# A change to a kernel

A Trainium2 kernel in raw Bass. Each change is traced through the code before it is run; then its result is given, and at the end why.

## The inputs

From the reference program:

~~~python
D_MODEL = 1024
BATCH = 1
SEQ = 1024
DEPTH = 2
N_A = DEPTH // 2
N_B = DEPTH - N_A
D_RNN = D_MODEL
LRU_BLOCK_W = 256
LRU_BLOCKS = D_RNN // LRU_BLOCK_W
CONV_W = 4
LRU_C = 8.0
N_HEADS = 16
HEAD_DIM = D_MODEL // N_HEADS
Q_BLOCK = 128
D_FF = ((8 * D_MODEL + 3 * 256 - 1) // (3 * 256)) * 256
EPS = 1e-6
kernel_name = "hawk_fox_yoco_hybrid"
_drawn_inputs = setup_inputs
def setup_inputs(seed: int = 0) -> dict:
    key = jax.random.key(seed)
    ks = jax.random.split(key, 20)
    f32 = jnp.float32
    nrm = lambda k, shape, fan_in: jax.random.normal(k, shape, f32) * (fan_in ** -0.5)
    gain = lambda k, shape: 1.0 + 0.01 * jax.random.normal(k, shape, f32)
    x = jax.random.normal(ks[0], (BATCH, SEQ, D_MODEL), f32)
    norm_mix = gain(ks[1], (DEPTH, D_MODEL))
    norm_ffn = gain(ks[2], (DEPTH, D_MODEL))
    w_ffn_in = nrm(ks[3], (DEPTH, D_MODEL, 2 * D_FF), D_MODEL)
    w_ffn_out = nrm(ks[4], (DEPTH, D_FF, D_MODEL), D_FF)
    w_rec_in = nrm(ks[5], (N_A, D_MODEL, 2 * D_RNN), D_MODEL)
    conv_w = nrm(ks[6], (N_A, CONV_W, D_RNN), CONV_W)
    conv_b = 0.01 * jax.random.normal(ks[7], (N_A, D_RNN), f32)
    w_lru_gates = nrm(ks[8], (N_A, LRU_BLOCKS, LRU_BLOCK_W, 2 * LRU_BLOCK_W), LRU_BLOCK_W)
    b_lru_gates = 0.01 * jax.random.normal(ks[9], (N_A, LRU_BLOCKS, 2 * LRU_BLOCK_W), f32)
    u = jax.random.uniform(ks[10], (N_A, D_RNN), f32, 0.9, 0.999)
    s = u ** (1.0 / LRU_C)
    lru_param = jnp.log(s) - jnp.log1p(-s)
    w_rec_out = nrm(ks[11], (N_A, D_RNN, D_MODEL), D_RNN)
    norm_kv = gain(ks[12], (D_MODEL,))
    w_kvf = nrm(ks[13], (D_MODEL, 2 * D_MODEL + N_HEADS), D_MODEL)
    b_forget = jnp.linspace(1.0, 5.0, N_HEADS, dtype=f32) + 0.1 * jax.random.normal(ks[14], (N_HEADS,), f32)
    w_q = nrm(ks[15], (N_B, D_MODEL, D_MODEL), D_MODEL)
    w_o = nrm(ks[16], (N_B, D_MODEL, D_MODEL), D_MODEL)
    norm_final = gain(ks[17], (D_MODEL,))
    return {"x": x, "norm_mix": norm_mix, "norm_ffn": norm_ffn, "w_ffn_in": w_ffn_in,
            "w_ffn_out": w_ffn_out, "w_rec_in": w_rec_in, "conv_w": conv_w, "conv_b": conv_b,
            "w_lru_gates": w_lru_gates, "b_lru_gates": b_lru_gates, "lru_param": lru_param,
            "w_rec_out": w_rec_out, "norm_kv": norm_kv, "w_kvf": w_kvf, "b_forget": b_forget,
            "w_q": w_q, "w_o": w_o, "norm_final": norm_final}
def setup_inputs(seed=0):
    import zlib
    import numpy as np
    out = dict(_drawn_inputs(seed))
    spreads = {}
    factors = {'norm_mix': 8.0,
     'norm_ffn': 17.058,
     'b_lru_gates': 8.0,
     'norm_kv': 101.22,
     'norm_final': 189.783,
     'conv_b': 3.266}
    for name, (base, spread) in spreads.items():
        noise = np.random.default_rng([zlib.crc32(name.encode()), seed]).standard_normal(out[name].shape)
        drawn = base * np.exp(spread * noise) if base else spread * noise
        out[name] = __import__('jax').numpy.asarray(drawn.astype(out[name].dtype))
    for name, factor in factors.items():
        out[name] = (out[name] * factor).astype(out[name].dtype)
    return out
~~~

## The kernel

This version passes the check below. Parts that the changes do not touch are left out, as marked.

~~~python
import concourse.bass as bass
from concourse import mybir
from contextlib import ExitStack
F32 = mybir.dt.float32
F32R = mybir.dt.float32r
BF16 = mybir.dt.bfloat16
ALU = mybir.AluOpType
ACT = mybir.ActivationFunctionType
AX = mybir.AxisListType
P = 128
BANK = 512
EPS = 1e-6
# ... lines 13 to 15 left out
class Turns:
# ... lines 17 to 19 left out
    def plan(self, name, order, iters=1, first=0, stride=1):
        assert all(order.count(s) % stride == 0 for s in order)
        self.segments[name] = (list(self.total), order, first, stride)
        for s in order:
            self.total[s] += iters
        return self
    def use(self, name, j, i=0):
        base, order, first, stride = self.segments[name]
        s = order[j]
        per = order.count(s) // stride
        return s, i * per + (base[s] - first * per + order[:j].count(s) + 1)
# ... lines 31 to 54 left out
def hawk_fox_yoco(nc, x, norm_mix, norm_ffn, w_ffn_in, w_ffn_out, w_rec_in, conv_w, conv_b,
                  w_lru_gates, b_lru_gates, lru_param, w_rec_out, norm_kv, w_kvf, b_forget,
                  w_q, w_o, norm_final, out):
    S, D = x.shape[1], x.shape[2]
    KT = D // P
    FF = w_ffn_out.shape[1]
    GROUPS = FF // (2 * P)
    BLOCKS, LW = w_lru_gates.shape[1], w_lru_gates.shape[2]
# ... lines 63 to 68 left out
    UNITS = 2 * RANGES
    assert KT == 8 and S == 2 * BANK and LW == 2 * P and HD == 64 and FF % (2 * P) == 0
    V_MIX, V_FFN, V_KV, V_FINAL = 0, 2 * KT, 4 * KT, 5 * KT
    V_CONVB, V_LRU, V_CONVW, V_GATEB = 6 * KT, 7 * KT, 8 * KT, (8 + TAPS) * KT
# ... lines 73 to 79 stand in the diff
        pieces.plan(f"ffn{f}E", [1, 2])
        if f == 0:
            pieces.plan("forget", [3])
            pieces.plan("attA", [0, 1, 0, 0, 0]).plan("attL", [1, 0, 1, 1, 0, 1, 0, 0], (PAIRS - 2) // 2, 1, 2)
            pieces.plan("attZ", [1, 0]).plan("attE", [1])
# ... lines 85 to 91 stand in the diff
        if f == 0:
            tiles.plan("forget", [3])
            tiles.plan("att", [1, 0] * QB + [2], PAIRS).plan("attE", OUT_STAT)
    tiles.plan("final", [0, 1, 2, 3] * 2)
    IN_FFN = [4 * BLOCKS, 4 * (BLOCKS + GROUPS)]
    OUT_FFN, OUT_ATT = [8 * BLOCKS, 8 * (BLOCKS + GROUPS + 1)], 8 * (BLOCKS + GROUPS)
    STAT = {"start": 0, "recE": 1, "ffn0E": 2, "attE": 3, "ffn1E": 4}
    LRU_STEPS, FORGET_STEPS = 16, 10
    T_PAIR = RANGES * (RANGES + 1)
    with ExitStack() as life:
# ... lines 102 to 143 left out
        tmp = [sb(f"tmp{b}", [P, S], F32) for b in range(4)]
        with ExitStack() as load:
            vrow = sb("vrow", [V_ALL, P], F32, load)
            xin = sb("xin", [P, QB, D], F32, load)
        with ExitStack() as rec:
            gelu = sb("gelu", [P, 2, S], F32, rec)
            ch = sb("ch", [P, 2, S], F32R, rec)
            cl = sb("cl", [P, 2, S], F32R, rec)
            yh = sb("yh", [P, 2, S], F32R, rec)
            yl = sb("yl", [P, 2, S], F32R, rec)
# ... lines 154 to 172 left out
        in_filled = sem("in_filled")
        gates_filled = sem("gates_filled")
# ... lines 175 to 178 left out
        out_filled = sem("out_filled")
# ... lines 180 to 193 left out
        y_ready = sem("y_ready")
        yh_ready = sem("yh_ready")
        yl_ready = sem("yl_ready")
# ... lines 197 to 233 left out
        def rec_piece(j, first):
            if j < 2:
                return cols(w_rec_in[0], first + (D + j * P))
            return cols(w_rec_in[0], first + (j - 2) * P)
        def rec_out_piece(j, first):
            return rows(w_rec_out[0], first, j * BANK, BANK)
# ... lines 240 to 248 left out
        def sq(seg, k):
            if seg == "attE":
                return (kv_tmp, q_tmp)[k % 2][:, :]
            return tmp[k % 2][:, :]
        GAIN = {"rec": V_MIX, "ffn0": V_FFN, "ffn1": V_FFN + KT, "K": V_KV, "V": V_KV, "Q": V_MIX + KT}
        def rec_free(j, b):
            first = isinstance(b, int) and b == 1
# ... lines 256 to 261 stand in the diff
                    (in_filled, g * 4 + (i0 + 1)), (out_filled, g * 8 + (o0 - 4)), (out_filled, g * 8 + o0)][j]
        def att_free(kind, i):
            return {"V": (w_filled, i * 16 - 16), "O": (kq_filled, i * 4 + 4),
                    "K": (v_filled, i * 2 + 2), "Q": (kq_filled, i * 4 + 6)}[kind]
        FFN_START = [
            [(out_filled, 8 * (BLOCKS - 1)), (out_filled, 8 * BLOCKS - 4), (out_filled, 8 * BLOCKS),
             (in_filled, IN_FFN[0] + 1)],
# ... lines 269 to 275 stand in the diff
                return {"V": pieces.use("attA", 2), "K": pieces.use("attA", 3), "Q": pieces.use("attA", 4),
                        "nextV": pieces.use("attL", 0, 1)}
            if loop is None:
# ... lines 279 to 282 left out
                    "nextV": pieces.use("attL", *nxt)}
        def mean_of(seg):
            if seg == "ffn1E":
# ... lines 286 to 292 stand in the diff
            return tiles.use("att", 2 * u + half, i)
        def f_before(i):
            return i * 22 - 12 if not isinstance(i, int) or i > 0 else 4
# ... lines 296 to 308 left out
        def _(sp):
            def load(use, src, k=KT, wait=True):
                slot, n = use
                if wait:
                    sp.wait_ge(lo_ready[slot], n - 1)
                dst = raw[slot][:, :] if k == 1 else raw[slot][:, :].rearrange("p (k n) -> p k n", k=k)
                sp.dma_start(dst, src).then_inc(loaded[slot], 16)
            for b in range(QB):
                sp.dma_start(xin[:, b, :], x[0, b * P:(b + 1) * P, :]).then_inc(x_loaded, 16)
            for first, v in ((V_MIX, norm_mix.rearrange("l (k p) -> (l k) p", p=P)),
# ... lines 319 to 324 left out
                             (V_GATEB, b_lru_gates[0].rearrange("b (m p) -> (b m) p", p=P))):
                sp.dma_start(vrow[first:first + v.shape[0], :], v).then_inc(vec_loaded, 16)
            sp.dma_start(bforget[:, :], b_forget.rearrange("(h a) -> h a", a=1)).then_inc(bforget_loaded, 16)
# ... lines 328 to 334 stand in the diff
                    if j == 1:
                        sp.wait_ge(lo_ready[slot], n - 1)
                    load(pieces.use("recL", j, b), rec_piece(j, first), wait=(j != 2))
                for j in range(2):
                    load(pieces.use("recL", 3 + j, b), rec_out_piece(j, first - LW), 2)
# ... lines 340 to 347 stand in the diff
                        sp.wait_ge(out_filled, OUT_FFN[1])
                    load(pieces.use(f"ffn{f}A", j), ffn_piece(f, kind, 0))
                with sp.Fori(1, GROUPS) as g:
                    for j, kind in enumerate(("G0", "O0", "O1", "U0", "G1", "U1")):
                        is_out = kind[0] == "O"
                        load(pieces.use(f"ffn{f}L", j, g), ffn_piece(f, kind, g - 1 if is_out else g),
                             2 if is_out else KT)
                for j, kind in enumerate(("O0", "O1")):
                    load(pieces.use(f"ffn{f}E", j), ffn_piece(f, kind, GROUPS - 1), 2)
            load_ffn(0)
            slot, n = pieces.use("forget", 0)
            sp.wait_ge(forget_dve, 1)
            sp.dma_start(raw[slot][:, :].rearrange("p (k n) -> p k n", k=KT)[:, :, 0:HEADS],
                         w_kvf[:, 2 * D:].rearrange("(k p) n -> p k n", p=P)).then_inc(loaded[slot], 16)
            for j, (kind, i) in enumerate((("K", 0), ("Q", 0), ("V", 0), ("K", 1), ("Q", 1))):
                load(pieces.use("attA", j), att_piece(kind, i))
            with sp.Fori(1, PAIRS - 2, 2) as i:
                for d in range(2):
                    for j, (kind, ahead) in enumerate((("V", 0), ("O", -1), ("K", 1), ("Q", 1))):
                        load(pieces.use("attL", 4 * d + j, i), att_piece(kind, i + (d + ahead)),
                             1 if kind == "O" else KT)
            load(pieces.use("attZ", 0), att_piece("V", PAIRS - 1))
            load(pieces.use("attZ", 1), att_piece("O", PAIRS - 2), 1)
            load(pieces.use("attE", 0), att_piece("O", PAIRS - 1), 1)
            load_ffn(1)
            for b in range(QB):
                for j in range(2):
                    sp.wait_ge(rows_ready[j], b + 1)
                sp.dma_start(out[0, b * P:(b + 1) * P, :], tmp[b % 4][:, :]).then_inc(rows_stored[b % 4], 16)
            for b in range(4):
                sp.wait_ge(rows_stored[b], 16 * (QB // 4))
        @block.gpsimd
        def _(pool):
# ... lines 381 to 396 left out
            with pool.Fori(0, PAIRS) as i:
# ... lines 398 to 400 left out
        def _(pe):
# ... lines 402 to 417 left out
            def in_tile(piece, tile):
                slot, n = piece
                acc = claim(tile)
                pe.wait_ge(lo_ready[slot], n)
                split_product(acc, [(*stationary(slot, k, 0, P), xh[:, k, :], xl[:, k, :])
                                    for k in range(KT)]).then_inc(in_filled, 1)
            def out_tiles(piece, tile_uses, hi, lo):
                slot, n = piece
                for m, tile in enumerate(tile_uses):
                    acc = claim(tile)
                    if m == 0:
                        pe.wait_ge(lo_ready[slot], n)
                    split_product(acc, [(*stationary(slot, k, m, BANK), hi[:, k, :], lo[:, k, :])
                                        for k in range(2)]).then_inc(out_filled, 1)
# ... lines 432 to 452 left out
            def out_epilogue(seg, piece_seg, hi, lo):
                def tile_of(m):
# ... lines 455 to 457 left out
                    split_product(acc, [(*stationary(slot, k, m % 4, BANK), hi[:, k, :], lo[:, k, :])
                                        for k in range(2)]).then_inc(out_filled, 1)
# ... lines 460 to 472 left out
            def rec_gates(seg, b, first):
                slot, n = pieces.use("gates", 0, b)
                pe.wait_ge(lo_ready[slot], n)
                pe.wait_ge(cl_ready, 2 * b + 2)
                for j, m in enumerate((2, 0, 3, 1)):
                    acc = claim(tiles.use(seg, first + j, b))
                    split_product(acc, [(*stationary(slot, k, m, BANK), ch[:, k, :], cl[:, k, :])
                                        for k in range(2)]).then_inc(gates_filled, 1)
# ... lines 481 to 487 stand in the diff
                for j in range(2):
                    out_tiles(pieces.use("recL", 3 + j, b),
# ... lines 490 to 495 stand in the diff
                def step(seg, j, t, g):
                    in_tile(pieces.use(seg, j, g), tiles.use(seg, t, g))
                for j in range(4):
                    step(f"ffn{f}A", j, j, 0)
                with pe.Fori(1, GROUPS) as g:
# ... lines 501 to 503 left out
                    for j in range(2):
                        out_tiles(pieces.use(seg, 1 + j, g),
# ... lines 506 to 626 left out
            def wo_tile(piece, tile, m):
# ... lines 628 to 630 left out
                split_product(acc, [(wh[slot][:, m * P:(m + 1) * P], wl[slot][:, m * P:(m + 1) * P],
                                     oh[:, :], ol[:, :])]).then_inc(out_filled, 1)
# ... lines 633 to 662 left out
        def _(act):
            def split_hi(use, free, gain=None, k0=0, k1=KT):
                slot, n = use
                if k0 == 0:
                    act.wait_ge(loaded[slot], n * 16)
                    if free is not None:
                        act.wait_ge(*free)
                if gain is None:
                    act.activation(wh[slot][:, :], raw[slot][:, :], ACT.Copy).then_inc(hi_ready[slot], 1)
                    return
                for k in range(k0, k1):
                    last = act.activation(wh[slot][:, k * P:(k + 1) * P], raw[slot][:, k * P:(k + 1) * P],
                                          ACT.Copy, scale=vec[:, gain + k:gain + k + 1])
                if k1 == KT:
                    last.then_inc(hi_ready[slot], 1)
            def halves_of_resid(seg, k):
                slot, t = tiles.use(seg, k)
                act.wait_ge(drained[slot], t)
                if seg != "ffn1E":
                    act.activation(xh[:, k, :], resid[:, k, :], ACT.Copy).then_inc(xh_ready, 1)
# ... lines 683 to 692 left out
            for j in range(2):
                split_hi(pieces.use("recA", j), None, GAIN["rec"])
            root("start")
            def conv_high(b, t):
                act.wait_ge(conv_ready, b * 2 + (t + 1))
                act.activation(ch[:, t, :], tmp[1 + 2 * t][:, :], ACT.Copy).then_inc(ch_ready, 1)
            def gate_gelu(seg, b, t):
                slot, n = tiles.use(seg, gate_tile(seg, t), b)
                act.wait_ge(drained[slot], n)
                act.activation(gelu[:, t, :], gelu[:, t, :], ACT.Gelu_apprx_tanh).then_inc(gelu_ready, 1)
            def lru_gates(seg, first, b, t):
                bias = V_GATEB
                r_slot, _ = tiles.use(seg, first + 2 * t, b)
# ... lines 706 to 713 stand in the diff
                               bias=vec[:, bass.ds(b * 4 + (bias + 2 + t), 1)]).then_inc(drained[r_slot], 1)
                act.wait_ge(gates_filled, b * 4 + (2 * t + 2))
                act.activation(tmp[2][:, :], ps[i_slot][:, :], ACT.Sigmoid,
                               bias=vec[:, bass.ds(b * 4 + (bias + t), 1)]).then_inc(drained[i_slot], 1)
                act.wait_ge(drained[r_slot], tiles.use(seg, first + 2 * t, b)[1])
                act.activation(tmp[1][:, :], tmp[0][:, :], ACT.Tanh,
                               scale=lru[:, 0, bass.ds(b * 2 + t, 1)]).then_inc(lru_act, 1)
                act.wait_ge(lru_act, b * 6 + (3 * t + 1))
                act.activation(tmp[0][:, :], tmp[0][:, :], ACT.Exp,
                               scale=lru[:, 1, bass.ds(b * 2 + t, 1)]).then_inc(lru_act, 1)
# ... lines 724 to 730 stand in the diff
            act.activation(lru[:, 1, :], lru[:, 0, :], ACT.Exp).then_inc(lru_step, 1)
            act.wait_ge(lru_step, 3)
            act.activation(lru[:, 3, :], lru[:, 2, :], ACT.Ln).then_inc(lru_step, 1)
            conv_high(0, 0)
# ... lines 735 to 769 stand in the diff
                    halves_of_resid(seg, k)
                    if k == 4:
                        nexts[1]()
                root(seg)
            def ffn(f):
                g = GAIN[f"ffn{f}"]
                seg0, seg = f"ffn{f}A", f"ffn{f}L"
                def silu(sg, tile, grp, t):
                    slot, n = tiles.use(sg, tile, grp)
                    act.wait_ge(drained[slot], n)
                    act.activation(tmp[t][:, :], tmp[t][:, :], ACT.Silu).then_inc(silu_ready, 1)
                def h_high(grp, t):
                    act.wait_ge(h_ready, grp * 2 + (2 * f * GROUPS + t + 1))
                    act.activation(hh[:, t, :], tmp[2 + t][:, :], ACT.Copy).then_inc(hh_ready, 1)
                split_hi(pieces.use(seg0, 2), FFN_START[f][2], g)
                silu(seg0, 0, 0, 0)
                split_hi(pieces.use(seg0, 3), FFN_START[f][3], g)
                h_high(0, 0)
                split_hi(pieces.use(seg, 0, 1), ffn_free(f, 0, 1), g)
                silu(seg0, 2, 0, 1)
                split_hi(pieces.use(seg, 1, 1), ffn_free(f, 1, 1))
                h_high(0, 1)
                def body(grp, last):
                    split_hi(pieces.use(seg, 2, grp), ffn_free(f, 2, grp))
                    silu(seg, 0, grp, 0)
                    split_hi(pieces.use(seg, 3, grp), ffn_free(f, 3, grp), g)
                    split_hi(pieces.use(seg, 4, grp), ffn_free(f, 4, grp), g)
                    split_hi(pieces.use(seg, 5, grp), ffn_free(f, 5, grp), g)
                    h_high(grp, 0)
                    if last:
                        split_hi(pieces.use(f"ffn{f}E", 0), FFN_END[f][0])
                    else:
                        split_hi(pieces.use(seg, 0, grp + 1), ffn_free(f, 0, grp + 1), g)
                    silu(seg, 10, grp, 1)
                    if last:
                        split_hi(pieces.use(f"ffn{f}E", 1), FFN_END[f][1])
                    else:
                        split_hi(pieces.use(seg, 1, grp + 1), ffn_free(f, 1, grp + 1))
                    h_high(grp, 1)
                with act.Fori(1, GROUPS - 1) as grp:
                    body(grp, False)
                body(GROUPS - 1, True)
            epilogue("recE", [lambda: split_hi(pieces.use("ffn0A", 0), FFN_START[0][0], GAIN["ffn0"]),
                              lambda: split_hi(pieces.use("ffn0A", 1), FFN_START[0][1], GAIN["ffn0"])])
            ffn(0)
            epilogue("ffn0E", [lambda: split_hi(pieces.use("forget", 0), (gates_filled, 4 * BLOCKS), V_KV),
                               lambda: split_hi(pieces.use("attA", 0), ATT_START[0], V_KV)])
            split_hi(pieces.use("attA", 1), ATT_START[1], GAIN["Q"])
# ... lines 818 to 823 left out
            split_hi(pieces.use("attA", 2), (kq_filled, 2), V_KV)
            def high_k(i, drains):
# ... lines 826 to 832 left out
                for j in range(2):
                    mine, other = slice(j * HD, (j + 1) * HD), slice((1 - j) * HD, (2 - j) * HD)
                    act.activation(kh[other, j, :], kh[mine, j, :].bitcast(F32), ACT.Copy).then_inc(kdup_ready, 1)
            high_k(0, 2)
            act.wait_ge(forget_dve, FORGET_STEPS)
            act.activation(c2[0:HEADS, :], o_tmp[0:HEADS, :], ACT.Copy).then_inc(c_ready, 1)
            def high_q(i, drains):
                act.wait_ge(f_drained, drains)
                for j in range(2):
                    mine = slice(j * HD, (j + 1) * HD)
                    act.activation(qs[mine, j, :], q_tmp[mine, :], ACT.Copy).then_inc(qh_ready, 1)
                for j in range(2):
                    mine, other = slice(j * HD, (j + 1) * HD), slice((1 - j) * HD, (2 - j) * HD)
                    act.wait_ge(kl_ready, i * 2 + (j + 1))
                    act.activation(kl[other, j, :], kl[mine, j, :].bitcast(F32), ACT.Copy).then_inc(kdup_ready, 1)
            def high_o(i):
                act.wait_ge(o_added, i * UNITS + UNITS)
                act.activation(oh[:, :], o_tmp[:, :], ACT.Copy).then_inc(oh_ready, 1)
# ... lines 851 to 858 left out
            def pair(i, uses, with_w=True, with_p=True, static=False):
# ... lines 860 to 863 left out
                for u, step in pair_steps(False, False):
                    m = int(step[1]) if len(step) > 1 else 0
                    if step == "X":
# ... lines 867 to 870 left out
                        act.activation(vs[:, 1, :, 0, :], src[:, 1], ACT.Copy).then_inc(vh_ready, 1)
                    elif step[0] == "S":
                        exponentials(i, u + 1, m)
                    elif step[0] == "T":
# ... lines 875 to 879 left out
                        act.activation(pth[t % 2][:, 0:width], t_ps[t % 2][:, 0:width], ACT.Copy).then_inc(pth_ready, 1)
                    elif step == "O":
# ... lines 882 to 884 left out
                        act.activation(o_low[(u - 1) % 2][:, :], o_ps[HD:P, :], ACT.Copy).then_inc(o_low_ready, 1)
# ... lines 886 to 915 left out
        def _(dve):
            def split_lo(use, gain=None, k0=0, k1=KT):
                slot, n = use
                if k0 == 0:
                    dve.wait_ge(hi_ready[slot], n)
                if gain is None:
                    dve.tensor_tensor(wl[slot][:, :], raw[slot][:, :], wh[slot][:, :].bitcast(F32),
                                      ALU.subtract).then_inc(lo_ready[slot], 1)
                    return
                for k in range(k0, k1):
                    c = slice(k * P, (k + 1) * P)
                    last = dve.scalar_tensor_tensor(out=wl[slot][:, c], in0=raw[slot][:, c],
                                                    scalar=vec[:, gain + k:gain + k + 1],
                                                    in1=wh[slot][:, c].bitcast(F32), op0=ALU.mult, op1=ALU.subtract)
                if k1 == KT:
                    last.then_inc(lo_ready[slot], 1)
# ... lines 932 to 935 left out
            def mean_square(seg):
# ... lines 937 to 939 left out
                dve.tensor_scalar(mean, total, 1.0 / D, EPS, ALU.mult, ALU.add).then_inc(drained[slot], 1)
# ... lines 941 to 944 left out
            def scaled(dst, tile, filled, count):
                slot, n = tile
                dve.wait_ge(filled, count)
                dve.tensor_tensor(dst, ps[slot][:, :], rstd[:, :], ALU.mult).then_inc(drained[slot], 1)
            def add_tile(tile, m, count):
                slot, _ = tile
                dve.wait_ge(out_filled, count)
                dve.tensor_tensor(resid[:, m, :], ps[slot][:, :], resid[:, m, :], ALU.add).then_inc(drained[slot], 1)
# ... lines 953 to 964 left out
            for j in range(2):
                split_lo(pieces.use("recA", j), g)
# ... lines 967 to 970 left out
            def conv_in(seg, b, t):
                scaled(tmp[2 * t][:, :], tiles.use(seg, t, b), in_filled, b * 4 + (t + 1))
            def conv(seg, b, t):
                r, acc = tmp[2 * t], tmp[2 * t + 1]
                dve.wait_ge(*conv_scaled(seg, b, t))
                tap = lambda k: vec[:, bass.ds(b * 2 + (V_CONVW + (TAPS - 1 - k) * KT + t), 1)]
                dve.tensor_scalar(acc[:, :], r[:, :], tap(0), vec[:, bass.ds(b * 2 + (V_CONVB + t), 1)],
                                  ALU.mult, ALU.add).then_inc(conv_step, 1)
                for k in range(1, TAPS):
                    dve.wait_ge(conv_step, b * (2 * (TAPS - 1)) + (t * (TAPS - 1) + k))
                    dve.scalar_tensor_tensor(out=acc[:, k:], in0=r[:, :S - k], scalar=tap(k), in1=acc[:, k:],
                                             op0=ALU.mult, op1=ALU.add).then_inc(
                                                 conv_step if k < TAPS - 1 else conv_ready, 1)
            def conv_low(b, t):
# ... lines 985 to 991 stand in the diff
                                  ALU.add).then_inc(lru_dve, 1)
                i_slot, i_n = tiles.use(seg, first + 2 * t + 1, b)
# ... lines 994 to 999 stand in the diff
                have(3)
                dve.tensor_tensor(tmp[1][:, :], tmp[1][:, :], tmp[3][:, :], ALU.mult).then_inc(lru_dve, 1)
                have(4)
                dve.tensor_tensor_scan(tmp[2][:, :], tmp[0][:, :], tmp[1][:, :], 0.0,
# ... lines 1004 to 1031 stand in the diff
                conv_in("recL", b, 0)
                dve.wait_ge(yl_ready, b * 2)
                conv_in("recL", b, 1)
                gate_scaled("recL", b, 0)
                add(0)
                conv("recL", b, 0)
                add(1, 2)
                conv_low(b, 0)
                conv("recL", b, 1)
                add(3, 4)
                split_lo(pieces.use("recL", 5, b), g)
                add(5)
                conv_low(b, 1)
                add(6)
# ... lines 1046 to 1052 stand in the diff
                                     op1=ALU.min).then_inc(lru_step, 1)
            dve.wait_ge(lru_step, 2)
            steps = [2]
            def lru_next(ins, more=1):
# ... lines 1057 to 1064 left out
            lru_next(dve.tensor_tensor(lru[:, 3, :], lru[:, 3, :], lru[:, 1, :], ALU.mult))
            lru_next(dve.tensor_tensor(lru[:, 3, :], lru[:, 3, :], lru[:, 4, :], ALU.mult))
            lru_next(dve.tensor_tensor(lru[:, 5, :], lru[:, 5, :], lru[:, 1, :], ALU.mult))
            lru_next(dve.tensor_tensor(lru[:, 3, :], lru[:, 3, :], lru[:, 5, :], ALU.add))
            lru_next(dve.tensor_scalar(lru[:, 2, :], lp, -1.0, 0.0, ALU.mult, ALU.max))
            lru_next(dve.tensor_tensor(lru[:, 3, :], lru[:, 3, :], lru[:, 2, :], ALU.add))
            lru_next(dve.tensor_scalar(lru[:, 0, :], lru[:, 3, :], LRU_C / 2, None, ALU.mult))
            lru_next(dve.tensor_scalar(lru[:, 1, :], lru[:, 3, :], -LRU_C, None, ALU.mult))
            assert steps[0] == LRU_STEPS, steps
            conv_in("recA", 0, 0)
            conv("recA", 0, 0)
            split_lo(pieces.use("recA", 3), g)
            conv_low(0, 0)
            split_lo(pieces.use("gates", 0, 0))
            conv_in("recA", 0, 1)
            conv("recA", 0, 1)
# ... lines 1081 to 1090 stand in the diff
                dve.wait_ge(sq_ready, STAT["ffn1E"] * KT + k + 1)
                dve.tensor_scalar(resid[:, k, :], resid[:, k, :], vec[:, V_FINAL + k:V_FINAL + k + 1], None,
                                  ALU.mult).then_inc(gained, 1)
            def behind(seg, k):
# ... lines 1095 to 1098 left out
            def epilogue(seg, out_count, nexts):
                nexts[0]()
                for k in range(KT):
                    add_tile(tiles.use(seg, k), k, out_count + k + 1)
# ... lines 1103 to 1109 left out
            def ffn(f):
                gain = GAIN[f"ffn{f}"]
                seg0, seg = f"ffn{f}A", f"ffn{f}L"
                def gate(sg, tile, grp, t):
                    scaled(tmp[t][:, :], tiles.use(sg, tile, grp), in_filled, grp * 4 + (IN_FFN[f] + 2 * t + 1))
                def hidden(sg, tile, grp, t):
                    use = tiles.use(sg, tile, grp)
                    scaled(tmp[2 + t][:, :], use, in_filled, grp * 4 + (IN_FFN[f] + 2 * t + 2))
                    dve.wait_ge(drained[use[0]], use[1])
                    dve.wait_ge(silu_ready, grp * 2 + (2 * f * GROUPS + t + 1))
                    dve.tensor_tensor(tmp[2 + t][:, :], tmp[2 + t][:, :], tmp[t][:, :], ALU.mult).then_inc(h_ready, 1)
                def h_low(grp, t):
                    dve.wait_ge(hh_ready, grp * 2 + (2 * f * GROUPS + t + 1))
                    dve.tensor_tensor(hl[:, t, :], tmp[2 + t][:, :], hh[:, t, :].bitcast(F32),
                                      ALU.subtract).then_inc(hl_ready, 1)
                split_lo(pieces.use(seg0, 2), gain)
                gate(seg0, 0, 0, 0)
                split_lo(pieces.use(seg0, 3), gain)
                hidden(seg0, 1, 0, 0)
                h_low(0, 0)
                split_lo(pieces.use(seg, 0, 1), gain)
                gate(seg0, 2, 0, 1)
                split_lo(pieces.use(seg, 1, 1))
                hidden(seg0, 3, 0, 1)
                h_low(0, 1)
                def body(grp, last):
                    split_lo(pieces.use(seg, 2, grp))
                    gate(seg, 0, grp, 0)
                    for j in range(2):
                        split_lo(pieces.use(seg, 3 + j, grp), gain)
                        for m in range(4 * j, 4 * j + 4):
                            add_tile(tiles.use(seg, 1 + m, grp), m, grp * KT + (OUT_FFN[f] + m + 1 - KT))
                    split_lo(pieces.use(seg, 5, grp), gain)
# ... lines 1143 to 1171 left out
            def project_half(j, half, count):
                h = slice(half * BANK, (half + 1) * BANK)
                dve.wait_ge(kq_filled, count)
                if j == 0:
                    dve.tensor_tensor(kv_tmp[:, h], f_ps, rstd[:, h], ALU.mult).then_inc(f_drained, 1)
                else:
                    dve.scalar_tensor_tensor(out=q_tmp[:, h], in0=f_ps, scalar=float(HD) ** -0.5, in1=rstd[:, h],
                                             op0=ALU.mult, op1=ALU.mult).then_inc(f_drained, 1)
# ... lines 1180 to 1191 left out
            dve.tensor_tensor(z, ps[f_slot][0:HEADS, :], rstd[0:HEADS, :], ALU.mult).then_inc(drained[f_slot], 1)
# ... lines 1193 to 1214 left out
            def pair(i, uses, with_w=True, with_p=True):
                for j in range(2):
# ... lines 1217 to 1220 left out
                    dve.tensor_scalar(sel[:, j, :], ones[:, :], negsel[:, bass.ds(i * 2 + j, 1)], None,
                                      ALU.mult).then_inc(sel_ready, 1)
                w = p = 0
                for u, step in pair_steps(with_w, with_p):
                    m = int(step[1]) if len(step) > 1 else 0
                    if step in "AB":
# ... lines 1227 to 1232 left out
                        dve.tensor_tensor(kv_tmp[:, h], f_bank(step), rstd[:, h], ALU.mult).then_inc(f_drained, 1)
# ... lines 1234 to 1246 left out
                    elif step[0] == "N":
# ... lines 1248 to 1253 left out
                        dve.tensor_scalar(pr, pr, rinv[:, n:n + 1], None, ALU.mult).then_inc(p_ready, 1)
# ... lines 1255 to 1294 left out
            for b in range(QB):
# ... lines 1296 to 1298 left out
                dve.tensor_scalar(tmp[b % 4][:, 0:BANK], ps[tiles.use("final", b)[0]][:, 0:BANK],
                                  row_rstd[:, b:b + 1], None, ALU.mult).then_inc(rows_ready[0], 1)
# ... lines 1301 to 1316 left out
~~~

## The check

Each version is built for the chip and then run in the instruction-level simulator with its race detector on. The run must end, and the outputs must be finite and agree with the reference within bounds. A version can fail by a data race, a semaphore race, a deadlock, NaN or inf, wrong values, a read of memory that it has not written, or a refusal by the build. The simulator fills memory that was never written with NaN and refuses most reads of bytes that still belong to an earlier tile.

## Change 1, to the kernel above

~~~diff
--- before.py
+++ after.py
@@ -73,7 +73,8 @@
     V_ALL = V_GATEB + BLOCKS * 2 * LW // P
     GATE_SLOT = 3
     pieces = Turns(4)
-    pieces.plan("recA", [0, 1, 2, 0]).plan("recL", [1, 2, 0, 1, 2, 0], BLOCKS - 1, 1).plan("recE", [1, 2])
+    pieces.plan("recA", [0, 1, 2, 0]).plan("recL", [1, 2, 0, 1, 2, 0], BLOCKS - 2, 1)
+    pieces.plan("recZ", [1, 2, 0, 1, 2, 0], 1, BLOCKS - 1).plan("recE", [1, 2])
     pieces.plan("gates", [3], BLOCKS)
     for f in range(2):
         pieces.plan(f"ffn{f}A", [0, 1, 2, 0]).plan(f"ffn{f}L", [1, 2, 0, 1, 2, 0], GROUPS - 1, 1)
@@ -85,7 +86,8 @@
     tiles = Turns(4)
     OUT_STAT = [0, 1, 2, 0, 1, 2, 0, 1, 3]
     tiles.plan("vec", [3]).plan("start", OUT_STAT)
-    tiles.plan("recA", [0, 1, 2, 3] * 2).plan("recL", [0, 1, 2, 3] * 4, BLOCKS - 1, 1).plan("recE", OUT_STAT)
+    tiles.plan("recA", [0, 1, 2, 3] * 2).plan("recL", [0, 1, 2, 3] * 4, BLOCKS - 2, 1)
+    tiles.plan("recZ", [0, 1, 2, 3] * 4, 1, BLOCKS - 1).plan("recE", OUT_STAT)
     for f in range(2):
         tiles.plan(f"ffn{f}A", [0, 1, 2, 3]).plan(f"ffn{f}L", [0, 1, 2, 3] * 3, GROUPS - 1, 1)
         tiles.plan(f"ffn{f}E", OUT_STAT)
@@ -256,6 +258,8 @@
             return [(in_filled, 2) if first else (out_filled, b * 8 - 12),
                     (in_filled, 3) if first else (out_filled, b * 8 - 8),
                     (in_filled, b * 4), (in_filled, b * 4 + 1), (in_filled, b * 4 + 2), (in_filled, b * 4 + 3)][j]
+        def rec_seg(b):
+            return "recZ" if isinstance(b, int) and b == BLOCKS - 1 else "recL"
         def ffn_free(f, j, g):
             i0, o0 = IN_FFN[f], OUT_FFN[f]
             return [(in_filled, g * 4 + (i0 - 2)), (in_filled, g * 4 + (i0 - 1)), (in_filled, g * 4 + i0),
@@ -269,7 +273,8 @@
             [(w_filled, 16 * (PAIRS - 1)), (out_filled, OUT_FFN[1]), (out_filled, OUT_FFN[1]),
              (in_filled, IN_FFN[1] + 1)]]
         FFN_END = [[(in_filled, IN_FFN[f] + 4 * GROUPS - 2), (in_filled, IN_FFN[f] + 4 * GROUPS - 1)] for f in range(2)]
-        REC_END = [(out_filled, 8 * (BLOCKS - 1) - 4), (out_filled, 8 * (BLOCKS - 1))]
+        REC_LAST = [None, None, None, (in_filled, 4 * BLOCKS - 3), (in_filled, 4 * BLOCKS - 2), (in_filled, 4 * BLOCKS - 1)]
+        REC_END = [(in_filled, 4 * BLOCKS), (out_filled, 8 * (BLOCKS - 1) - 4)]
         ATT_START = [(in_filled, IN_FFN[1]), (out_filled, OUT_ATT - 4)]
         def att_uses(i, loop=None, d=0):
             if loop is None and d == 0:
@@ -286,7 +291,7 @@
                 return row_rstd[:, :], ps[3][:, 0:QB]
             return rstd[:, :], ps[3][:, :]
         def gate_tile(seg, t):
-            return 2 + t if seg == "recA" else (2, 11)[t]
+            return {"recA": (2, 3), "recL": (2, 11), "recZ": (2, 7)}[seg][t]
         def range_of(u):
             return RANGE_ORDER[u % RANGES]
         def s_tile(i, u, half):
@@ -328,7 +333,7 @@
             for j in range(4):
                 load(pieces.use("recA", j), rec_piece(j, 0))
             load(pieces.use("gates", 0, 0), w_lru_gates[0, 0].rearrange("(k p) n -> p k n", p=P), 2)
-            with sp.Fori(1, BLOCKS) as b:
+            with sp.Fori(1, BLOCKS - 1) as b:
                 first = b * LW
                 slot, n = pieces.use("recL", 2, b)
                 for j in range(3):
@@ -340,8 +345,14 @@
                 load(pieces.use("recL", 5, b), rec_piece(3, first))
                 load(pieces.use("gates", 0, b),
                      w_lru_gates[0, bass.ds(b, 1)].rearrange("b (k p) n -> p (b k) n", p=P), 2)
+            b, first = BLOCKS - 1, (BLOCKS - 1) * LW
+            for j in range(4):
+                load(pieces.use("recZ", j, b), rec_piece(j, first))
+            load(pieces.use("gates", 0, b), w_lru_gates[0, b].rearrange("(k p) n -> p k n", p=P), 2)
             for j in range(2):
-                load(pieces.use("recE", j), rec_out_piece(j, (BLOCKS - 1) * LW), 2)
+                load(pieces.use("recZ", 4 + j, b), rec_out_piece(j, first - LW), 2)
+            for j in range(2):
+                load(pieces.use("recE", j), rec_out_piece(j, first), 2)
             def load_ffn(f):
                 for j, kind in enumerate(("G0", "U0", "G1", "U1")):
                     if f == 1 and j == 2:
@@ -481,7 +492,7 @@
             for j in range(4):
                 in_tile(pieces.use("recA", j), tiles.use("recA", j))
             rec_gates("recA", 0, 4)
-            with pe.Fori(1, BLOCKS) as b:
+            with pe.Fori(1, BLOCKS - 1) as b:
                 for j in range(3):
                     in_tile(pieces.use("recL", j, b), tiles.use("recL", j, b))
                 pe.wait_ge(yl_ready, 2 * b)
@@ -490,6 +501,15 @@
                               [tiles.use("recL", 3 + 4 * j + m, b) for m in range(4)], yh, yl)
                 in_tile(pieces.use("recL", 5, b), tiles.use("recL", 11, b))
                 rec_gates("recL", b, 12)
+            b = BLOCKS - 1
+            for j in range(3):
+                in_tile(pieces.use("recZ", j, b), tiles.use("recZ", j, b))
+            rec_gates("recZ", b, 3)
+            in_tile(pieces.use("recZ", 3, b), tiles.use("recZ", 7, b))
+            pe.wait_ge(yl_ready, 2 * b)
+            for j in range(2):
+                out_tiles(pieces.use("recZ", 4 + j, b),
+                          [tiles.use("recZ", 8 + 4 * j + m, b) for m in range(4)], yh, yl)
             pe.wait_ge(yl_ready, 2 * BLOCKS)
             out_epilogue("recE", "recE", yh, yl)
             def ffn(f):
@@ -706,8 +726,7 @@
                 i_slot, _ = tiles.use(seg, first + 2 * t + 1, b)
                 act.wait_ge(gates_filled, b * 4 + (2 * t + 1))
                 if t == 1:
-                    act.wait_ge(yh_ready, b * 2 + 1)
-                    act.wait_ge(yl_ready, b * 2 + 1)
+                    act.wait_ge(y_ready, b * 2 + 1)
                 else:
                     act.wait_ge(cl_ready, b * 2 + 2)
                 act.activation(tmp[0][:, :], ps[r_slot][:, :], ACT.Sigmoid,
@@ -724,7 +743,7 @@
                 act.activation(tmp[1][:, :], tmp[1][:, :], ACT.Sqrt, bias=TINY).then_inc(lru_act, 1)
             def y_high(b, t):
                 act.wait_ge(y_ready, b * 2 + (t + 1))
-                act.activation(yh[:, t, :], tmp[2][:, :], ACT.Copy).then_inc(yh_ready, 1)
+                act.activation(yh[:, t, :], gelu[:, t, :], ACT.Copy).then_inc(yh_ready, 1)
             g = GAIN["rec"]
             split_hi(pieces.use("recA", 2), None, g)
             act.wait_ge(lru_step, 1)
@@ -735,35 +754,48 @@
             split_hi(pieces.use("recA", 3), (in_filled, 1), g)
             split_hi(pieces.use("gates", 0, 0), None)
             conv_high(0, 1)
-            def rec_gates(seg, first, b, last):
-                for j in range(2 if last else 3):
-                    if last:
-                        split_hi(pieces.use("recE", j), REC_END[j])
-                    else:
-                        split_hi(pieces.use("recL", j, b + 1), rec_free(j, b + 1), g)
+            def rec_gates(seg, first, b):
+                for j in range(3):
+                    split_hi(pieces.use(rec_seg(b + 1), j, b + 1), rec_free(j, b + 1), g)
                 lru_gates(seg, first, b, 0)
                 y_high(b, 0)
-                if not last:
+                if not (isinstance(b, int) and b == BLOCKS - 2):
                     split_hi(pieces.use("recL", 3, b + 1), rec_free(3, b + 1))
                 lru_gates(seg, first, b, 1)
-                if not last:
+                if not (isinstance(b, int) and b == BLOCKS - 2):
                     split_hi(pieces.use("recL", 4, b + 1), rec_free(4, b + 1))
                 y_high(b, 1)
-            def rec_body(b, last):
+            def rec_body(b):
                 conv_high(b, 0)
                 split_hi(pieces.use("recL", 5, b), rec_free(5, b), g)
                 conv_high(b, 1)
                 gate_gelu("recL", b, 0)
                 split_hi(pieces.use("gates", 0, b), (gates_filled, b * 4))
                 gate_gelu("recL", b, 1)
-                rec_gates("recL", 12, b, last)
+                rec_gates("recL", 12, b)
             for t in range(2):
                 gate_gelu("recA", 0, t)
             act.wait_ge(lru_step, LRU_STEPS)
-            rec_gates("recA", 4, 0, False)
-            with act.Fori(1, BLOCKS - 1) as b:
-                rec_body(b, False)
-            rec_body(BLOCKS - 1, True)
+            rec_gates("recA", 4, 0)
+            with act.Fori(1, BLOCKS - 2) as b:
+                rec_body(b)
+            rec_body(BLOCKS - 2)
+            b = BLOCKS - 1
+            conv_high(b, 0)
+            split_hi(pieces.use("gates", 0, b), (gates_filled, b * 4))
+            conv_high(b, 1)
+            split_hi(pieces.use("recZ", 3, b), REC_LAST[3], g)
+            gate_gelu("recZ", b, 0)
+            split_hi(pieces.use("recZ", 4, b), REC_LAST[4])
+            split_hi(pieces.use("recZ", 5, b), REC_LAST[5])
+            lru_gates("recZ", 3, b, 0)
+            gate_gelu("recZ", b, 1)
+            split_hi(pieces.use("recE", 0), REC_END[0])
+            lru_gates("recZ", 3, b, 1)
+            split_hi(pieces.use("recE", 1), REC_END[1])
+            act.wait_ge(out_filled, 8 * b)
+            for t in range(2):
+                y_high(b, t)
             def epilogue(seg, nexts):
                 nexts[0]()
                 for k in range(KT):
@@ -985,7 +1017,7 @@
                 dve.wait_ge(ch_ready, b * 2 + (t + 1))
                 dve.tensor_tensor(cl[:, t, :], tmp[2 * t + 1][:, :], ch[:, t, :].bitcast(F32),
                                   ALU.subtract).then_inc(cl_ready, 1)
-            def lru_scan(seg, first, b, t):
+            def lru_scan(seg, first, b, t, between=None):
                 def have(k):
                     dve.wait_ge(lru_dve, b * 10 + (5 * t + k))
                 dve.tensor_tensor(tmp[3][:, :], ch[:, t, :].bitcast(F32), cl[:, t, :].bitcast(F32),
@@ -994,6 +1026,8 @@
                 dve.wait_ge(drained[i_slot], i_n)
                 have(1)
                 dve.tensor_tensor(tmp[3][:, :], tmp[3][:, :], tmp[2][:, :], ALU.mult).then_inc(lru_dve, 1)
+                if between is not None:
+                    between()
                 dve.wait_ge(lru_act, b * 6 + (3 * t + 3))
                 dve.scalar_tensor_tensor(out=tmp[1][:, :], in0=tmp[0][:, :], scalar=1.0, in1=tmp[1][:, :],
                                          op0=ALU.add, op1=ALU.mult).then_inc(lru_dve, 1)
@@ -1004,28 +1038,25 @@
                                        ALU.mult, ALU.add).then_inc(lru_dve, 1)
                 have(5)
                 dve.wait_ge(gelu_ready, b * 2 + (t + 1))
-                dve.tensor_tensor(tmp[2][:, :], tmp[2][:, :], gelu[:, t, :], ALU.mult).then_inc(y_ready, 1)
+                dve.tensor_tensor(gelu[:, t, :], tmp[2][:, :], gelu[:, t, :], ALU.mult).then_inc(y_ready, 1)
             def y_low(b, t):
                 dve.wait_ge(yh_ready, b * 2 + (t + 1))
-                dve.tensor_tensor(yl[:, t, :], tmp[2][:, :], yh[:, t, :].bitcast(F32),
+                dve.tensor_tensor(yl[:, t, :], gelu[:, t, :], yh[:, t, :].bitcast(F32),
                                   ALU.subtract).then_inc(yl_ready, 1)
             def gate_scaled(seg, b, t):
                 scaled(gelu[:, t, :], tiles.use(seg, gate_tile(seg, t), b), in_filled, b * 4 + (3 + t))
-            def rec_lru(seg, first, b, last):
-                for j in range(2 if last else 3):
-                    if last:
-                        split_lo(pieces.use("recE", j))
-                    else:
-                        split_lo(pieces.use("recL", j, b + 1), g)
+            def rec_lru(seg, first, b):
+                for j in range(3):
+                    split_lo(pieces.use(rec_seg(b + 1), j, b + 1), g)
                 lru_scan(seg, first, b, 0)
                 y_low(b, 0)
-                if not last:
+                if rec_seg(b + 1) == "recL":
                     split_lo(pieces.use("recL", 3, b + 1))
                 lru_scan(seg, first, b, 1)
-                if not last:
+                if rec_seg(b + 1) == "recL":
                     split_lo(pieces.use("recL", 4, b + 1))
                 y_low(b, 1)
-            def rec_body(b, last):
+            def rec_body(b):
                 def add(*which):
                     for m in which:
                         add_tile(tiles.use("recL", 3 + m, b), m, b * KT + (m + 1 - KT))
@@ -1046,7 +1077,7 @@
                 split_lo(pieces.use("gates", 0, b))
                 add(7)
                 gate_scaled("recL", b, 1)
-                rec_lru("recL", 12, b, last)
+                rec_lru("recL", 12, b)
             split_lo(pieces.use("recA", 2), g)
             lp = vec[:, V_LRU:V_LRU + KT]
             dve.scalar_tensor_tensor(out=lru[:, 0, :], in0=lp, scalar=-1.0, in1=lp, op0=ALU.mult,
@@ -1081,10 +1112,36 @@
             conv_low(0, 1)
             for t in range(2):
                 gate_scaled("recA", 0, t)
-            rec_lru("recA", 4, 0, False)
-            with dve.Fori(1, BLOCKS - 1) as b:
-                rec_body(b, False)
-            rec_body(BLOCKS - 1, True)
+            rec_lru("recA", 4, 0)
+            with dve.Fori(1, BLOCKS - 2) as b:
+                rec_body(b)
+            rec_body(BLOCKS - 2)
+            def last_add(*which):
+                for m in which:
+                    add_tile(tiles.use("recZ", 8 + m, BLOCKS - 1), m, (BLOCKS - 2) * KT + m + 1)
+            def scale_and_add():
+                gate_scaled("recZ", b, 1)
+                split_lo(pieces.use("recE", 0))
+                last_add(0, 1)
+            b = BLOCKS - 1
+            conv_in("recZ", b, 0)
+            conv("recZ", b, 0)
+            conv_low(b, 0)
+            split_lo(pieces.use("gates", 0, b))
+            dve.wait_ge(yl_ready, b * 2)
+            conv_in("recZ", b, 1)
+            conv("recZ", b, 1)
+            conv_low(b, 1)
+            split_lo(pieces.use("recZ", 3, b), g)
+            gate_scaled("recZ", b, 0)
+            split_lo(pieces.use("recZ", 4, b))
+            split_lo(pieces.use("recZ", 5, b))
+            lru_scan("recZ", 3, b, 0)
+            lru_scan("recZ", 3, b, 1, scale_and_add)
+            split_lo(pieces.use("recE", 1))
+            last_add(2, 3, 4, 5, 6, 7)
+            for t in range(2):
+                y_low(b, t)
             slot, _ = pieces.use("forget", 0)
             dve.memset(raw[slot][:, :], 0.0).then_inc(forget_dve, 1)
             def final_gain(k):
~~~

### Trace

1. Hunks in order.
- Plans: `recL` shrinks to BLOCKS-2 = 2 trips (b=1,2). New `recZ` (b=3) has piece slots [1,2,0,1,2,0] and 16 tiles over PSUM slots 0..3.
- `rec_seg` is added. `REC_LAST` is new and `REC_END` is changed. `gate_tile` gives (2,7) for recZ.
- SP: the loop stops at b=2, then static loads of recZ 0..3, gates, recZ 4,5, recE.
- PE: recZ runs in-tiles 0,1,2, gates (tiles 3..6), in-tile 7, out tiles 8..15.
- ACT: `lru_gates` t=1 waits `y_ready`; `y_high` reads `gelu`; the last block is written out.
- DVE: `lru_scan` gets `between`; y goes to `gelu` in place; `y_low` reads `gelu`; the last block is written out.

2. Turns arithmetic. For recZ with i=3, first=3, per=2, `i * per + (base[s] - first * per + ...)` reduces to base plus position. Pieces on slot 0 before recZ: 2+4 = 6, so the first recZ use there is 7. The order of slots is the order of use on SP, ACT and DVE. This closes.

3. Are the recZ piece-reuse waits right? Slot 1 piece 0 waits `(out_filled, b * 8 - 12)` = 12, which is block 2's first out piece. Piece 1 waits 16, piece 2 waits `in_filled` 12. `REC_LAST` gives 13, 14, 15, the in-tiles of pieces 0, 1, 2. `REC_END[0]` = 16 covers piece 3's in-tile; `REC_END[1]` = 20 covers piece 4's out tiles. `FFN_START[0][0]` = `out_filled` 24 covers piece 5. All agree.

4. SP: piece 3 (slot 1) waits for the split_lo of recZ 0, which `rec_lru` of b=2 performs; gates wait for block 2's gates split. rec_out rows use `first - LW` = 512, the rows of block 2, and recE uses 768. Nothing is stuck here.

5. Does dropping the `yh_ready`/`yl_ready` waits before the t=1 sigmoids leave tmp unprotected? `y_ready` is incremented by the multiply that follows `have(5)`, so the scan's reads of tmp[0], tmp[1] and that multiply's read of tmp[2] are over. `y_high` and `y_low` now read `gelu[:, t, :]`, so tmp[2] has no later reader. Safe.

6. Is `gelu` rewritten too soon? `gate_scaled` of the next block comes on DVE after `y_low`, which waited `yh_ready`, so ACT's read is complete. yh in block 3 is guarded by `act.wait_ge(out_filled, 8 * b)` = 24, because gates no longer follow the out tiles. Also safe.

7. PSUM turns in recZ: tile 3 slot 3, tile 4 slot 0, tile 5 slot 1, tile 6 slot 2, tile 7 slot 3. Thus r0=3, i0=4, r1=5, i1=6, and the gate inputs are tile 2 (slot 2) and tile 7 (slot 3). `drained[3]` reaches tile 7's count only after the r0 sigmoid (tile 3) and then the drain of tile 7. `drained[2]` reaches tile 6's count only after `gate_scaled` t=0 (tile 2) and then the i1 sigmoid.

8. Queue order in block 3 on ACT, from the printed lines: `conv_high(b, 0)`, gates split, `conv_high(b, 1)`, recZ 3 split, `gate_gelu("recZ", b, 0)`, recZ 4 and 5 splits, `lru_gates("recZ", 3, b, 0)`, `gate_gelu("recZ", b, 1)`, recE 0 split, `lru_gates("recZ", 3, b, 1)`.
On DVE: convolutions, splits, `gate_scaled("recZ", b, 0)`, splits of recZ 4 and 5, `lru_scan("recZ", 3, b, 0)`, then `lru_scan("recZ", 3, b, 1, scale_and_add)`.

9. Can everything up to the first scan run? PE fills 0, 1, 2 at `in_filled` 13, 14, 15. Gates need slots 3, 0, 1, 2 drained: block 2's i1, `conv_in` 0, `conv_in` 1, `gate_scaled` 0, all of which arrive. `gate_gelu` 0 follows. `lru_gates` t=0 needs `gates_filled` 13 and 14 and `cl_ready` 8, which arrive. The t=0 scan needs `lru_act` 18+3 = 21 and `gelu_ready` 7; both arrive. `y_ready` becomes 7. PE fills tile 7 once r0 is drained, giving `in_filled` 16.

10. Where does the second gate tile get drained? Only by `scale_and_add`, whose first line is `gate_scaled("recZ", b, 1)`. It is called as `between()` inside `lru_scan` t=1. The lines ahead of it there include `dve.wait_ge(drained[i_slot], i_n)`, `have(1)` and the multiply by tmp[2]. With first=3 and t=1, `first + 2 * t + 1` = 6: slot 2, the i1 tile. So DVE stands until i1 is drained, before it scales tile 7.

11. Who drains i1? ACT's second sigmoid in `lru_gates("recZ", 3, b, 1)`, with `.then_inc(drained[i_slot], 1)`. That call stands after `gate_gelu("recZ", b, 1)`, whose `act.wait_ge(drained[slot], n)` concerns tile 7, slot 3. That count comes only from `gate_scaled("recZ", b, 1)`.
So ACT waits for DVE's tile-7 drain, and DVE waits for ACT's i1 sigmoid. The page on PSUM in the Trainium skill states that the ScalarE and VectorE queues are strict FIFO, so neither can step past its wait.

12. Could another increment release either side? `drained[2]`'s next user after tile 6 is out tile 10, which PE can write only after claiming slot 2, and its drain is `last_add(2, ...)`, later on DVE. `drained[3]`'s next user after tile 7 is out tile 11, likewise later. The lines of `claim` are left out, but PE increments only `in_filled`, `gates_filled` and `out_filled` in the printed matmuls. Stray counts are ruled out by the one-drain-per-tile lines `scaled`, `add_tile` and the two sigmoids.
In contrast, the recA and recL paths scale both gate tiles before `rec_lru`, so no such loop exists there.

13. Remaining places. `scale_and_add` reads `b`, bound to 3 before its call. `last_add` counts are 16+m+1, right for block 3's out tiles. Static `bass.ds` indices are plain integers, and the operand forms are unchanged. A one-trip `Fori(1, 2)` appears on ACT and DVE, harmless on the printed lines.

14. Weighing: the piece counts, tmp reuse and yh guard all hold, and no race is seen ahead of block 3. The cycle between `gate_gelu("recZ", b, 1)` and the `drained[i_slot]` wait in the second scan occurs on every schedule, before any output is stored. The forecast is a hang in the last recurrent block.

Verdict before the run: it deadlocks (chance of passing: 3 in 100).

### Result

The version deadlocked.

~~~text
DeadlockException: Deadlock detected!
simulate(): machine quiescent with 42 timeline(s) still parked — deadlock:
  core 0 I-1468: parked on SemWait { wait: SyncWait { sync_type: semaphore, id: 116, ant_name: Some("drained1"), wait_mode: sem_ge_imm, wait_value: Some(15), wait_reg: None }, receive_overhead_ns: 29 }
  core 0 I-1486: parked on Device
~~~

## Trying a fix

Step 11 found this fault. The printed `drained1` wait for 15 is likely `claim` for `recZ` tile 9: slot 1's count becomes 15 only when tile 5, the r1 gate, is drained by ACT's sigmoid, which stands behind `gate_gelu("recZ", b, 1)`. The message does not name the waiting engine.

~~~diff
--- before.py
+++ after.py
@@ -790,7 +790,7 @@
             split_hi(pieces.use("recZ", 5, b), REC_LAST[5])
             lru_gates("recZ", 3, b, 0)
-            gate_gelu("recZ", b, 1)
             split_hi(pieces.use("recE", 0), REC_END[0])
             lru_gates("recZ", 3, b, 1)
+            gate_gelu("recZ", b, 1)
             split_hi(pieces.use("recE", 1), REC_END[1])
             act.wait_ge(out_filled, 8 * b)
~~~

Both t=1 sigmoids then need only filled gates and `y_ready` 7, so DVE can pass the i1 drain and scale tile 7. The recE 0 split stays ahead of `scale_and_add`'s `split_lo`. `gelu_ready` 8 still precedes the y multiply, and `out_filled` 20 and 24 remain reachable. All counts stay the same, and the moved activation touches only `gelu`. The remaining risk is a fault in block 3's tail or in left-out lines that the hang hid. Chance of passing: 88 in 100.

The patched version passed the check.

The pass confirms that the moved `gate_gelu("recZ", b, 1)` cures the hang, in the simulator; the patched version was not run on a chip. It keeps the change's new block order and `scale_and_add` as the callback. It gives up the gelu's place ahead of the t=1 sigmoids on ACT, where it could never run: its tile is scaled only after the i1 sigmoid, and PE fills that tile only after all four gate tiles. Placing the printed wait at `claim` for tile 9 rests on a left-out line and stays likely.

## Why change 1 failed

The deciding rule comes from the code's waits, with the PSUM page's strict FIFO queues for ScalarE and VectorE: two in-order queues hang when each stands at a wait that only a later line of the other meets. In the earlier kernel both gate tiles were scaled on DVE before `rec_lru`, so neither gelu depended on a sigmoid behind it. A chip would hang too (not run).

The trace in hindsight. The forecast was right, and by the real cause. Steps 10 and 11 decided it, and they hold. The recount of the slots, the `lru_act` value 21 and the reuse waits 12 to 16, 20 and 24 agrees with the code. The trace did not name the wait in the message, but its steps imply it. Step 12 noted that `claim` is left out, so placing that wait is likely, not shown. The patched version's pass settles for the simulator the doubts over `gelu`, yh and piece reuse that steps 3 to 6 closed; those counts and waits are unchanged there.

To carry over. When work is moved into a callback inside another routine, list the waits that stand before the call, and check that the engine which meets them does not itself first wait, on its in-order queue, for what the callback does.
